# A change to a kernel

A Trainium2 kernel in raw Bass. Each change is traced through the code before it is run; then its result is given, and at the end why.

## The inputs

From the reference program:

~~~python
D_MODEL = 1024
BATCH = 1
SEQ = 1024
DEPTH = 2
N_ATTN_HEADS = 4
QK_NOPE_DIM = 128
QK_ROPE_DIM = 64
QK_HEAD_DIM = QK_NOPE_DIM + QK_ROPE_DIM
V_HEAD_DIM = 128
Q_RANK = 256
KV_RANK = 128
ATTN_WIDTH = N_ATTN_HEADS * V_HEAD_DIM
ROPE_THETA = 10000.0
Q_BLOCK = 128
CONV_CH = 512
CONV_WIDTH = 31
CONV_PAD = CONV_WIDTH // 2
D_MIX = ATTN_WIDTH + CONV_CH
IN_WIDTH = Q_RANK + KV_RANK + QK_ROPE_DIM + 2 * CONV_CH
N_EXPERTS = 16
CAPACITY_FACTOR = 2
EXPERT_FF = 1024
N_MOD = 6
EPS = 1e-6
DEPTH_2 = 1
HEAD_DIM = 64
D_A = D_MODEL // 4
D_B = 3 * D_MODEL // 8
D_C = 3 * D_MODEL // 8
D_MIX_2 = D_A + D_B + D_C
N_HEADS_A = D_A // HEAD_DIM
N_BLOCKS_B = D_B // HEAD_DIM
N_HEADS_C = D_C // HEAD_DIM
CHUNK = 128
CONV_B = 4
LRU_C = 8.0
LORA_W = 64
LORA_A = 64
LORA_G = 128
D_FF = 2816
CONV_FF = 3
LN_EPS = 1e-5
GN_EPS = 64e-5
P_A = 2 * D_A
P_B = 2 * D_B
P_C = 3 * D_C + LORA_W + LORA_A + LORA_G
P_IN = P_A + P_B + P_C
_first_inputs = second_inputs
_drawn_inputs = setup_inputs
def setup_inputs(seed=0):
    out = dict(first_inputs(seed))
    for name, value in second_inputs(seed + 1).items():
        if name != "x":
            out[name + "_2"] = value
    return out
def setup_inputs(seed=0):
    import zlib
    import numpy as np
    out = dict(_drawn_inputs(seed))
    spreads = {}
    factors = {'q_latent_g': 8.0,
     'q_head_g': 8.0,
     'k_head_g': 7.7,
     'conv_b': 3.987,
     'conv_norm_b': 7.432,
     'rwkv_k_k_2': 5.958,
     'rwkv_ln_w_2': 2.809,
     'rwkv_ln_b_2': 2.916}
    for name, (base, spread) in spreads.items():
        noise = np.random.default_rng([zlib.crc32(name.encode()), seed]).standard_normal(out[name].shape)
        drawn = base * np.exp(spread * noise) if base else spread * noise
        out[name] = __import__('jax').numpy.asarray(drawn.astype(out[name].dtype))
    for name, factor in factors.items():
        out[name] = (out[name] * factor).astype(out[name].dtype)
    return out
~~~

## The kernel

This version passes the check below. Parts that the changes do not touch are left out, as marked.

~~~python
import math
from contextlib import ExitStack, contextmanager
import numpy as np
import concourse.bass as bass
from concourse import mybir
F32 = mybir.dt.float32
BF16 = mybir.dt.bfloat16
I32 = mybir.dt.int32
U32 = mybir.dt.uint32
ALU = mybir.AluOpType
ACT = mybir.ActivationFunctionType
AX_X = mybir.AxisListType.X
P = 128
S = 1024
D = 1024
# ... lines 16 to 21 left out
HEADS, NOPE, ROPE, VD = 4, 128, 64, 128
QKD = NOPE + ROPE
Q_RANK, KV_RANK = 256, 128
# ... lines 25 to 29 left out
N_EXP, FF = 16, 1024
# ... lines 31 to 33 left out
HD = 64
D_A, D_B, D_C = D // 4, 3 * D // 8, 3 * D // 8
KA, KB, KCC = D_A // P, D_B // P, D_C // P
# ... lines 37 to 101 left out
class Core:
    def __init__(self, nc, ctx):
        def sb(name, shape, dt=F32):
            return ctx.enter_context(nc.sbuf_tensor(name, shape, dt, allow_name_mangling=True))
# ... lines 106 to 118 left out
        self.ps = ctx.enter_context(nc.psum_tensor("ps", [P, 8, HALF], F32))
    def c(self, name, n=1, rows=P):
        return self.con[0:rows, CON[name]:CON[name] + n]
# ... lines 122 to 127 left out
class Modulation:
    GATES = (2, 5)
    def __init__(self, core, b, which, w, bias, b_row, rows, slots, accs, sems):
        self.core, self.nc, self.b, self.which = core, core.nc, b, which
        self.w, self.bias, self.b_row, self.rows, self.slots, self.accs = w, bias, b_row, rows, slots, accs
# ... lines 133 to 165 left out
        nc, core, acc = self.nc, self.core, self.accs[i % len(self.accs)]
# ... lines 167 to 175 left out
    def keep(self, dve, i, bank):
        nc, core, v = self.nc, self.core, self.rows[i]
        dve.wait_ge(self.summed, i + 1)
        if v in self.GATES:
            dve.wait_ge(self.bias_loaded, 16 * self.biases)
            row = self.gate_row(v)
            nc.vector.tensor_tensor(row, row, flat(core.ps[:, bank:bank + 2, :]), ALU.add).then_inc(self.kept, 1)
# ... lines 183 to 189 left out
        self.core, self.a, self.mod = core, a, mod
# ... lines 191 to 198 left out
        core, a, mod = self.core, self.a, self.mod
# ... lines 200 to 207 left out
        nc, core = self.core.nc, self.core
# ... lines 209 to 218 left out
        nc, core, mod = self.core.nc, self.core, self.mod
# ... lines 220 to 256 left out
def root_row(core, act, t, squared, rooted):
    nc = core.nc
    act.wait_ge(squared, t + 1)
    nc.scalar.activation(core.squares[:, t:t + 1], core.squares[:, t:t + 1], ACT.Sqrt, bias=core.c("eps"),
                         scale=1.0 / D).then_inc(rooted, 1)
# ... lines 262 to 288 left out
def keep_half_act(core, act, half, banks, shift_at, turned, kept_act):
    nc = core.nc
    for k in range(0, KD, 2):
        n = KD * half + k
        act.wait_ge(turned, n + 1)
        nc.scalar.activation(core.h[:, k, half * HALF:(half + 1) * HALF], core.ps[:, banks[n % len(banks)], :], ACT.Identity,
                             bias=core.mod[:, shift_at + k:shift_at + k + 1],
                             scale=core.gain[:, k:k + 1]).then_inc(kept_act, 1)
# ... lines 297 to 307 left out
class Arenas:
    def __init__(self, nc, ctx):
        def sb(name, shape):
            return ctx.enter_context(nc.sbuf_tensor(name, shape, F32, allow_name_mangling=True))
# ... lines 312 to 334 left out
TURNS = [(n, kind) for n in range(QT) for kind in ((Q_TURN, ROPE_TURN, K_TURN, KR_TURN) if n % 2 else (Q_TURN, ROPE_TURN, K_TURN))]
# ... lines 336 to 365 left out
def mix_one(core, ar, a, l, x_in, entry, w_out_landed, mod, opening):
    nc = core.nc
    scale = 1.0 / math.sqrt(QKD)
# ... lines 369 to 389 left out
    x, y, ps, h = ar.x, ar.y, core.ps, core.h
# ... lines 391 to 394 left out
    with ExitStack() as held, stage(
# ... lines 396 to 407 left out
        def sb(name, shape):
            return held.enter_context(nc.sbuf_tensor(name, shape, F32, allow_name_mangling=True))
# ... lines 410 to 414 left out
        with nc.Block() as block:
# ... lines 416 to 433 left out
            def _(pe):
# ... lines 435 to 471 left out
                pe.wait_ge(gated, 1)
# ... lines 473 to 476 left out
                pe.wait_ge(gated, 2)
# ... lines 478 to 483 left out
                pe.wait_ge(gated, 3)
                if mod is not None:
                    mod.total(pe, 0, 4)
                    mod.total(pe, 1, 6)
                    pe.wait_ge(gated, 4)
# ... lines 489 to 492 left out
                def free(n):
                    t, i = divmod(n - len(ring), 4)
                    if n < len(ring):
                        if n == 2:
                            pe.wait_ge(gated, 4)
# ... lines 498 to 501 left out
                    elif i == R_:
                        pe.wait_ge(r_kept, t + 1)
# ... lines 504 to 520 left out
                def turn_heads(n, kind):
                    at = TURNS.index((n, kind)) - 2
                    if at >= 0:
                        had, what = TURNS[at]
# ... lines 525 to 608 left out
            def _(act):
# ... lines 610 to 627 left out
                def square_latents(t):
# ... lines 629 to 634 left out
                    nc.scalar.activation(spare[:, Q_RANK:Q_RANK + KV_RANK], ps[:, b, Q_RANK:Q_RANK + KV_RANK], ACT.Square,
                                         scale=1.0 / math.sqrt(KV_RANK), accum_out=lat_sum[:, t, 1:2]).then_inc(lat_squared, 1)
# ... lines 637 to 639 left out
                    nc.scalar.activation(lat_inv[:, t, :], lat_sum[:, t, 0:2], ACT.Sqrt, bias=core.c("eps")).then_inc(lat_rooted, 1)
                def keep_latents(t):
                    act.wait_ge(lat_turned, t + 1)
                    b = 2 + t % 2
                    for k, (dest, g) in enumerate(((cqT[:, 0], core.p1("q_latent_g", 0)), (cqT[:, 1], core.p1("q_latent_g", 1)),
                                                   (ckvT, core.p1("kv_latent_g")))):
                        nc.scalar.activation(dest[:, t * P:(t + 1) * P], ps[:, b, k * P:(k + 1) * P], ACT.Copy,
                                             scale=g).then_inc(latT_kept, 1)
# ... lines 648 to 658 left out
                for n in range(QT + 2):
# ... lines 660 to 670 left out
                    if n < QT:
# ... lines 672 to 686 left out
                        nc.scalar.activation(raw_r[:, b, :], ps[:, bank_of(n, R_), 0:HEADS * ROPE], ACT.Copy).then_inc(r_kept, 1)
# ... lines 688 to 693 left out
                        nc.scalar.activation(k_inv[:, t, :], k_inv[:, t, :], ACT.Sqrt, bias=kr_bias[:, t:t + 1],
                                             scale=1.0 / QKD).then_inc(k_rooted, 1)
                    if n >= 2:
                        act.wait_ge(head_turned, turns_to(n - 2, K_TURN))
                        nc.scalar.activation(kT[:, 0:HEADS, had * P:(had + 1) * P],
                                             ps[:, turn_bank(n - 2, K_TURN), :].rearrange("p (m n) -> p m n", m=HEADS),
                                             ACT.Copy, scale=gqk[:]).then_inc(kT_kept, 1)
                act.wait_ge(q_summed, QT)
                nc.scalar.activation(q_inv[:], q_inv[:], ACT.Sqrt, bias=core.c("eps"), scale=1.0 / QKD).then_inc(scales, 1)
                def exponentials(u):
# ... lines 704 to 708 left out
                    nc.scalar.activation(probs[:, u % 2, :], flat(ps[:, b:b + 2, :]), ACT.Exp, bias=shift[:, u:u + 1],
                                         scale=q_inv[:, t, m:m + 1], accum_out=total[:, u:u + 1]).then_inc(probs_ready, 1)
# ... lines 711 to 731 left out
            def _(dve):
                done, pieces = [0], [0]
                def tap():
# ... lines 735 to 737 left out
                    if done[0]:
                        dve.wait_ge(tapped, done[0])
# ... lines 740 to 758 left out
                def gate(j):
# ... lines 760 to 763 left out
                    nc.vector.tensor_tensor(dest, dest, flat(ps[:, b:b + 2, :]), ALU.mult).then_inc(gated, 1)
                    dve.wait_ge(gated, j + 1)
# ... lines 766 to 791 left out
                for part in range(2):
                    g = core.rope_gains[:, part * hr:(part + 1) * hr].unsqueeze(1).to_broadcast([P, QT, hr])
                    nc.vector.tensor_tensor(cosg[:, :, part, :], core.cos[:], g, ALU.mult).then_inc(tabled, 1)
                    nc.vector.tensor_tensor(sing[:, :, part, :], core.sin[:], g, ALU.mult).then_inc(tabled, 1)
# ... lines 796 to 829 left out
                def turn_q_rope(n):
                    b, c = n % 2, n % 3
                    src = raw_r[:, b, :].rearrange("p (m n) -> p m n", m=HEADS)
                    part = [qm[:, b, i, :].rearrange("p (m n) -> p m n", m=HEADS) for i in range(2)]
                    dve.wait_ge(r_kept, n + 1)
                    for i, table in enumerate((cosg, sing)):
                        g = table[:, PREP[n]].rearrange("p a n -> p (a n)").unsqueeze(1).to_broadcast([P, HEADS, ROPE])
                        nc.vector.tensor_tensor(part[i], src, g, ALU.mult).then_inc(q_mult, 1)
# ... lines 838 to 885 left out
                nc.vector.tensor_scalar(q_inv[:], q_inv[:], scale, None, ALU.mult).then_inc(scales, 1)
# ... lines 887 to 905 left out
def out_projection_one(core, ar, a, l, w_landed, affT, stored, x_in, x_rows, n_rows_out):
# ... lines 907 to 912 left out
    ps, h, ws = core.ps, core.h, ar.w_out
# ... lines 914 to 918 left out
    peak, total, bias, warm = take(QT), take(QT), take(N_EXP), take(1)
# ... lines 920 to 923 left out
    with ExitStack() as held, stage(nc, "r_loaded", "grouped", "weighed", "added", "gained", "squared", "rooted", "inverted", "normed",
# ... lines 925 to 936 left out
        with nc.Block() as block:
# ... lines 938 to 1059 left out
            def _(act):
                def root_channels(t):
                    act.wait_ge(ch_aggr, t + 1)
                    nc.scalar.activation(mv[:, t, 1:2], mv[:, t, 1:2], ACT.Sqrt, bias=core.c("eps")).then_inc(ch_rooted, 1)
                def keep_channels(m):
                    half, j = divmod(m, KC)
                    act.wait_ge(ch_back, m + 1)
                    nc.scalar.activation(ar.conv(j)[:, half * HALF:(half + 1) * HALF], ps[:, bank_of("b", m), :], ACT.Silu,
                                         bias=core.p1("conv_norm_b", j), scale=core.p1("conv_norm_g", j)).then_inc(ch_kept, 1)
# ... lines 1069 to 1078 left out
                def exponentials(g):
                    lo, hi = groups[g]
                    act.wait_ge(less_peak, g + 1)
                    nc.scalar.activation(less[:, lo:hi, :], less[:, lo:hi, :], ACT.Exp).then_inc(exp_ready, 1)
# ... lines 1083 to 1091 left out
                for t in range(3, QT):
# ... lines 1093 to 1097 left out
                    if t == 6:
                        exponentials(1)
                        act.wait_ge(tables, 2)
                        nc.scalar.activation(warm, bias[:, 0:1], ACT.Sqrt, scale=0.0).then_inc(tables, 1)
                act.wait_ge(tables, 3)
                nc.scalar.activation(warm, bias[:, 0:1], ACT.Exp, scale=0.0).then_inc(tables, 1)
                exponentials(2)
            @block.vector
            def _(dve):
# ... lines 1107 to 1133 left out
                def weigh(g):
                    lo, hi = groups[g]
                    n = hi - lo
                    each = [P, n, N_EXP]
                    dve.wait_ge(scored, hi)
                    nc.vector.tensor_reduce(peak[:, lo:hi], less[:, lo:hi, :], AX_X, ALU.max).then_inc(peak_found, 1)
# ... lines 1140 to 1143 left out
                    nc.vector.tensor_reduce(total[:, lo:hi], less[:, lo:hi, :], AX_X, ALU.add).then_inc(summed, 1)
                    dve.wait_ge(summed, g + 1)
                    nc.vector.reciprocal(total[:, lo:hi], total[:, lo:hi]).then_inc(total_ready, 1)
# ... lines 1147 to 1203 left out
def experts(core, ring, landed, mats, affT, stored, idx, gate, n_rows, x_rows, shift_at, mod, next_one):
# ... lines 1205 to 1223 left out
    with ExitStack() as held, stage(
# ... lines 1225 to 1229 left out
        def sb(name, shape, dt=F32):
            return held.enter_context(nc.sbuf_tensor(name, shape, dt, allow_name_mangling=True))
# ... lines 1232 to 1243 left out
        ps = core.ps
        listsT = ps[:, 1, 0:2 * rows].rearrange("p (a e) -> p a e", a=2)
        other = ps[:, 2, 0:2 * N_EXP].rearrange("p (a e) -> p a e", a=2)
        with nc.Block() as block:
# ... lines 1248 to 1381 left out
            def _(act):
                def keep_tokens(e):
# ... lines 1384 to 1386 left out
                    for k in range(KD):
                        nc.scalar.activation(xeT[e % 2][:, k * P:(k + 1) * P], ps[:, 6 + k // 4, (k % 4) * P:(k % 4 + 1) * P],
                                             ACT.Identity, bias=core.mod[:, shift_at + k:shift_at + k + 1],
                                             scale=core.gain[:, k:k + 1]).then_inc(xeT_kept, 1)
# ... lines 1391 to 1473 left out
QUARTER = S // 4
# ... lines 1475 to 1489 left out
        self.kkd, self.rd, self.bi, self.ki, self.vv, self.hb = (tiles(arrays[:, 3 * i * S:3 * (i + 1) * S], KCC) for i in range(6))
# ... lines 1491 to 1523 left out
        self.sq = buffer(KCC * QUARTER).rearrange("p (q n) -> p q n", q=KCC)
# ... lines 1525 to 1529 left out
        self.U, = grids(1)
        self.R, self.ST, self.tmp = (buffer(KCC * CH).rearrange("p (q n) -> p q n", q=KCC) for _ in range(3))
        late = core.h[:, 5:8, :].rearrange("p a s -> p (a s)")
        self.w_s, self.wT = (late[:, i * 512:(i + 1) * 512].rearrange("p (h n) -> p h n", h=4) for i in range(2))
# ... lines 1534 to 1549 left out
        self.gated = flat_uv[:, 2 * S:3 * S].rearrange("p (i n) -> p i n", i=2)
# ... lines 1551 to 1554 left out
def mix_two(core, z, a, x_in, w_out_landed):
    nc = core.nc
    h, ps = core.h, core.ps
# ... lines 1558 to 1569 left out
    for q in range(KCC):
        SHIFT.update({("R", q): 2 + 3 * q, ("K", q): 3 + 3 * q, ("V", q): 4 + 3 * q})
# ... lines 1572 to 1576 left out
    chunk_names = [
        "prod_ready", "at_copied", "y_masked", "y_init", "arb_made", "akk_made", "ark_made", "am_made0", "am_made1", "g_made0", "g_made1",
        "g_kept0", "g_kept1", "t_made0", "t_made1", "t_kept0", "t_kept1", "y_ready0", "y_ready1", "y_made0", "y_made1",
        "tok_ready", "tok_kept", "w_ready", "w_kept", "state_blank", "r_ready", "r_kept", "u_ready", "u_kept", "o1_ready", "o1_kept",
        "o_ready", "o_kept", "s_ready", "s_summed", "s_made",
        "w_turned", "w_masked", "v_stats", "v_aggr", "v_rooted", "v_normed", "mixed", "gated", "ya_turned", "ya_kept",
        "mean_sum", "centred", "o_squared", "var_sum", "o_rooted", "o_inverted", "o_scaled", "o_biased", "g_ready", "yc_made"]
    with ExitStack() as held, stage(nc, *names) as sems, stage(nc, *chunk_names) as chunk_sems:
# ... lines 1585 to 1589 left out
        (prod_ready, at_copied, y_masked, y_init, arb_made, akk_made, ark_made, am0, am1, gm0, gm1,
         gk0, gk1, tm0, tm1, tk0, tk1, yr0, yr1, ym0, ym1,
         tok_ready, tok_kept, w_ready, w_kept, state_blank, r_ready, r_kept, u_ready, u_kept, o1_ready, o1_kept,
         o_ready, o_kept, s_ready, s_summed, s_made,
         w_turned, w_masked, v_stats, v_aggr, v_rooted, v_normed, mixed, gated, ya_turned, ya_kept,
         mean_sum, centred, o_squared, var_sum, o_rooted, o_inverted, o_scaled, o_biased, g_ready, yc_made) = chunk_sems
        am_made, g_made, g_kept, t_made, t_kept, y_ready, y_made = (
            (am0, am1), (gm0, gm1), (gk0, gk1), (tm0, tm1), (tk0, tk1), (yr0, yr1), (ym0, ym1))
        pair_at, two_at, bank_at = {}, {}, {}
        def pair_free(key):
            what, n = key
            if what == "XR":
                return xr_kept, n + 1
            if what == "YG":
                return yg_kept, n + 1
            if what in ("gate_r", "gate_i"):
                return gates_kept, 2 * n + (1 if what == "gate_r" else 2)
            if what == "shift":
                return shifted, n + 1
            if what in ("w", "a"):
                return wa_kept, 2 * n + (1 if what == "w" else 2)
            if what == "ss":
                return ss_rooted, n + 1
            if what == "bonus":
                return bonus, n + 1
            return uv_kept, 2 * n + 2
        def two_free(key):
            what, n = key[0], key[1]
            if what == "G":
                return g_kept[n % 2], LEVELS * (n // 2) + key[2]
# ... lines 1620 to 1639 stand in the diff
            return (0, 2) if n % 2 == 0 else (2, 3)
        def by_bank(x):
            return x.rearrange("p (b q) n -> p b q n", b=2)
        def by_head(x):
            return x.rearrange("p q (h n) -> p h q n", h=2)
        def over(mask, *shape):
            for _ in shape:
                mask = mask.unsqueeze(1)
            return mask.to_broadcast([P, *shape, CH])
        def side(i):
            return slice(i * HD, (i + 1) * HD)
        def chunk(s):
            return slice(s * CH, (s + 1) * CH)
        def pair_of_chunks(j):
# ... lines 1654 to 1656 left out
        with nc.Block() as block:
            @block.tensor
            def _(pe):
                def claim_pair(*key):
                    n = len(pair_at)
                    pair_at[key] = 2 * (n % 4)
# ... lines 1663 to 1665 left out
                def project(j, *key, halves=(0, 1), entering=False):
                    b = pair_at[key] if key in pair_at else claim_pair(*key)
# ... lines 1668 to 1677 left out
                def by_corners(b, left, right):
                    for i in range(NH):
                        for corner in range(2):
                            bank = (i + corner) % 2
                            last = nc.tensor.matmul(ps[side(corner), b + bank, :], left[side(corner), side(corner)],
                                                    right[side(corner), bank * HALF:(bank + 1) * HALF], start=True, stop=True)
                    return last
                def lru_gates(k):
# ... lines 1686 to 1688 left out
                    for g, what in enumerate(("gate_r", "gate_i")):
                        by_corners(claim_pair(what, k), z.gates[:, g, k, :], lru_xc[k % 2]).then_inc(gates_ready, 1)
# ... lines 1691 to 1701 left out
                def pair_sum(what, q, ready, done):
                    pe.wait_ge(ready, q + 1)
                    by_corners(claim_pair(what, q), core.c("pair", P), t3).then_inc(done, 1)
# ... lines 1705 to 1747 left out
                def claim_two(*key):
                    n = len(two_at)
                    two_at[key] = 2 * (n % 3)
                    if n >= 3:
                        pe.wait_ge(*two_free(list(two_at)[n - 3]))
                    return two_at[key]
                def claim(*key):
                    n = len(bank_at)
                    bank_at[key] = 6 + n % 2
                    if n >= 2:
                        pe.wait_ge(*bank_free(list(bank_at)[n - 2]))
# ... lines 1759 to 1819 left out
                def state_read(s):
# ... lines 1821 to 1825 left out
                    for q in range(KCC):
                        for hd in range(2):
                            last = nc.tensor.matmul(ps[side(hd), b + hd, chunk(q)], z.kkd[side(hd), q, chunk(s)], z.ST[side(hd), q, :],
                                                    start=True, stop=True)
                    last.then_inc(r_ready, 1)
                def solve(s):
                    j, c = divmod(s, 2)
                    b = claim_two("U", s)
                    pe.wait_ge(r_kept, 2 * s + 2)
                    pe.wait_ge(t_kept[j % 2], (LEVELS + 1) * (j // 2) + LEVELS + 1)
                    for q in range(KCC):
                        for hd in range(2):
                            last = nc.tensor.matmul(ps[side(c), b + hd, chunk(q)], z.Xh[j % 2][side(hd), q, side(c)], z.R[side(hd), q, :],
                                                    start=True, stop=True)
                    last.then_inc(u_ready, 1)
                def emit(s):
                    j, c = divmod(s, 2)
                    b = claim_two("O1", s)
                    for q in range(KCC):
                        for hd in range(2):
                            last = nc.tensor.matmul(ps[side(hd), b + hd, chunk(q)], z.ST[side(hd), q, :], z.rd[side(hd), q, chunk(s)],
# ... lines 1847 to 1849 left out
                    at = bank_at["O", s]
                    pe.wait_ge(u_kept, s + 1)
                    pe.wait_ge(arb_made, j + 1)
                    pe.wait_ge(ark_made, j + 1)
                    for q in range(KCC):
                        for left, right, first in ((z.vT[j % 3], z.ARK[j % 3], True), (z.U, z.ARB[j % 3], False)):
                            for hd in range(2):
                                last = nc.tensor.matmul(ps[side(hd), at, chunk(q)], left[side(c), q, side(hd)], right[side(c), KCC * hd + q, :],
                                                        start=first, stop=not first)
                    last.then_inc(o_ready, 1)
                def state_step(s):
                    j, c = divmod(s, 2)
                    claim("S", s)
                    at = bank_at["S", s]
                    pe.wait_ge(tok_kept, 3 * j + 3)
                    for q in range(KCC):
                        for left, right, first in ((z.kiT[j % 3], z.vT[j % 3], True), (z.biT[j % 3], z.U, False)):
                            for hd in range(2):
                                last = nc.tensor.matmul(ps[side(hd), at, chunk(q)], left[side(c), q, side(hd)], right[side(c), q, side(hd)],
                                                        start=first, stop=not first)
                    last.then_inc(s_ready, 1)
                def quarter_sums(what, src, lhsT, qr, ready, n_ready, done):
                    pe.wait_ge(ready, n_ready)
                    for n in (2 * qr, 2 * qr + 1):
                        claim(what, n)
                        lo, hi = part_of(n)
                        out = ps[:, bank_at[what, n], 0:(hi - lo) * QUARTER].rearrange("p (q n) -> p q n", n=QUARTER)
                        for q in range(lo, hi):
                            last = nc.tensor.matmul(out[:, q - lo, :], lhsT(q), src(q), start=True, stop=True)
# ... lines 1879 to 1888 stand in the diff
                    if i == 0 and not late:
                        pe.wait_ge(sgu_loaded, 48)
                        claim("w_s", 0)
                        for hd in range(4):
                            last = nc.tensor.transpose(ps[:, bank_at["w_s", 0], hd * P:(hd + 1) * P], z.w_s[:, hd, :], core.c("ident", P))
                        last.then_inc(w_turned, 1)
                    if i == 1 and late:
                        pe.wait_ge(w_masked, 1)
                        pe.wait_ge(v_normed, QT + 2)
                        for hd in range(4):
                            claim("mix", hd)
                            nc.tensor.matmul(ps[:, bank_at["mix", hd], :], z.wT[:, hd, :], z.uv[:, :, D_A + hd * HD:D_A + (hd + 1) * HD],
                                             start=True, stop=True).then_inc(mixed, 1)
                    if i == 2 and not late:
                        pe.wait_ge(gated, 4)
                        for m in range(4):
                            claim("ya", m)
                            k, half = divmod(m, 2)
                            for j in range(4):
                                last = nc.tensor.transpose(ps[:, bank_at["ya", m], j * P:(j + 1) * P],
# ... lines 1909 to 1973 left out
            def _(sp):
# ... lines 1975 to 1990 left out
                for g, w in enumerate((a["lru_w_a_2"], a["lru_w_x_2"])):
                    for half in range(2):
                        side = slice(half * HD, (half + 1) * HD)
                        sp.dma_start(z.gates[side, g, :, half * HD:(half + 1) * HD],
                                     w.rearrange("(k two) i j -> two i k j", two=2)[half]).then_inc(small_loaded, 16)
                sp.dma_start(z.w2a2[0:HD, :], a["rwkv_w2_2"]).then_inc(small_loaded, 16)
                sp.dma_start(z.w2a2[HD:P, :], a["rwkv_a2_2"]).then_inc(small_loaded, 16)
# ... lines 1998 to 2004 left out
                sp.dma_start(z.w_s, a["sgu_w_2"].rearrange("h t s -> t h s")).then_inc(sgu_loaded, 16)
# ... lines 2006 to 2048 left out
            def _(act):
# ... lines 2050 to 2059 left out
                def keep_x(k):
                    act.wait_ge(grouped, 2 * k + 1)
                    nc.scalar.activation(z.xr[:, k, :], flat(pair(("XR", k))), ACT.Copy).then_inc(xr_kept, 1)
                def keep_y(k):
                    act.wait_ge(grouped, 2 * k + 2)
                    nc.scalar.activation(z.yg[:, k, :], flat(pair(("YG", k))), ACT.Gelu_apprx_tanh).then_inc(yg_kept, 1)
                def lru(k):
# ... lines 2067 to 2070 left out
                    nc.scalar.activation(r, flat(pair(("gate_r", k))), ACT.Sigmoid, bias=core.p2("lru_b_a", k)).then_inc(gates_kept, 1)
                    act.wait_ge(gates_ready, 2 * k + 2)
                    nc.scalar.activation(ig, flat(pair(("gate_i", k))), ACT.Sigmoid, bias=core.p2("lru_b_x", k)).then_inc(gates_kept, 1)
# ... lines 2074 to 2076 left out
                    nc.scalar.activation(th, r, ACT.Tanh, scale=z.lam[:, 5, k:k + 1]).then_inc(decayed, 1)
                    nc.scalar.activation(dec, r, ACT.Exp, scale=z.lam[:, 4, k:k + 1]).then_inc(decayed, 1)
                    act.wait_ge(ratio_ready, k + 2)
                    nc.scalar.activation(lru_u, lru_u, ACT.Sqrt).then_inc(lru_rooted, 1)
                def copy_shift(n):
# ... lines 2082 to 2084 left out
                    nc.scalar.activation(shifts[n], flat(pair(("shift", n))), ACT.Copy, scale=z.mu1[:, mu_of[n]:mu_of[n] + 1]).then_inc(copied, 1)
# ... lines 2086 to 2088 left out
                nc.scalar.activation(z.lam[:, 0, :], z.lam[:, 0, :], ACT.Exp, scale=-1.0).then_inc(decayed, 1)
# ... lines 2090 to 2101 left out
                nc.scalar.activation(z.wa[0:HD, :], z.wa[0:HD, :], ACT.Tanh).then_inc(acted, 1)
                act.wait_ge(shifted, SHIFT["XG"] + 1)
                nc.scalar.activation(z.xg, z.xg, ACT.Sigmoid).then_inc(acted, 1)
                def delta_inputs(q):
# ... lines 2106 to 2112 left out
                    nc.scalar.activation(t3, z.ki[:, q, :], ACT.Square, scale=core.p2("k_k", q)).then_inc(kk_squared, 1)
                    copy_shift(SHIFT["V", q])
                    act.wait_ge(wa_ready, 2 * q + 1)
                    nc.scalar.activation(t0, flat(pair(("w", q))), ACT.Sigmoid, bias=core.p2("w0", q)).then_inc(wa_kept, 1)
                    act.wait_ge(wa_ready, 2 * q + 2)
                    nc.scalar.activation(t1, flat(pair(("a", q))), ACT.Sigmoid, bias=core.p2("a0", q)).then_inc(wa_kept, 1)
                    act.wait_ge(ss_ready, q + 1)
                    nc.scalar.activation(t3, flat(pair(("ss", q))), ACT.Sqrt).then_inc(ss_rooted, 1)
                    act.wait_ge(cum_ready, q + 1)
                    nc.scalar.activation(t0, t0, ACT.Exp, scale=-DECAY).then_inc(exps, 1)
                    nc.scalar.activation(z.hb[:, q, :], t2, ACT.Exp, scale=DECAY).then_inc(exps, 1)
                    nc.scalar.activation(z.pc[:, q, :], chunks(t2)[:, :, CH - 1], ACT.Exp, scale=-DECAY).then_inc(exps, 1)
                    act.wait_ge(exps, 4 * q + 3)
                    nc.scalar.activation(t2, t2, ACT.Exp, scale=-DECAY).then_inc(exps, 1)
                for q in range(KCC):
                    delta_inputs(q)
                for t in range(QT):
                    act.wait_ge(uv_made, t + 1)
                    nc.scalar.activation(z.uv[:, t, :], pair(("uv", t // 2))[:, t % 2, :], ACT.Gelu_apprx_tanh).then_inc(uv_kept, 1)
# ... lines 2132 to 2149 left out
                def keep_tokens(j, i, what, dest, sign=1.0):
                    act.wait_ge(tok_ready, 3 * j + i)
                    nc.scalar.activation(dest[j % 3], one_bank((what, j)), ACT.Copy, scale=sign).then_inc(tok_kept, 1)
                def keep_key_values(j):
                    act.wait_ge(w_ready, j + 1)
                    if j >= 2:
                        act.wait_ge(r_kept, 4 * (j - 1))
                    nc.scalar.activation(by_bank(z.W[j % 2]), two(("W", j)), ACT.Copy).then_inc(w_kept, 1)
                def keep_solved(s):
                    rows = side(s % 2)
                    act.wait_ge(u_ready, s + 1)
                    nc.scalar.activation(by_head(z.U)[rows], two(("U", s))[rows], ACT.Copy).then_inc(u_kept, 1)
                def keep_state_out(s):
                    act.wait_ge(o1_ready, s + 1)
                    for hd in range(2):
                        nc.scalar.activation(z.rd[side(hd), :, chunk(s)], two(("O1", s))[side(hd), hd], ACT.Copy).then_inc(o1_kept, 1)
                def square_out(qr):
# ... lines 2167 to 2179 stand in the diff
                        nc.scalar.activation(z.mv[:, :, 1], z.mv[:, :, 1], ACT.Sqrt, bias=core.c("ln_eps")).then_inc(v_rooted, 1)
                    if i == 2 and not late:
                        for m in range(4):
                            act.wait_ge(ya_turned, m + 1)
                            k, half = divmod(m, 2)
                            nc.scalar.activation(z.y_a[k][:, half * HALF:(half + 1) * HALF], ps[:, bank_at["ya", m], :], ACT.Copy).then_inc(ya_kept, 1)
                    qr, odd = divmod(i - 4, 2)
                    if 0 <= qr < 3 and not odd:
                        if late:
                            root_out(qr)
                        else:
                            square_out(qr)
                for i in range(PAIRS + 2):
                    new, old, s = i, i - 1, 2 * (i - 2)
                    has_new, has_old, has_s = new < PAIRS, 0 <= old < PAIRS, s >= 0
# ... lines 2195 to 2226 left out
            def _(dve):
# ... lines 2228 to 2300 left out
                def add_bonus(q):
                    dve.wait_ge(bonus_ready, q + 1)
                    nc.vector.tensor_tensor(z.hb[:, q, :], z.vv[:, q, :], flat(pair(("bonus", q))), ALU.mult).then_inc(bonus, 1)
                def delta_inputs(q):
                    kk, rd, bi, ki, hb = (m[:, q, :] for m in (z.kkd, z.rd, z.bi, z.ki, z.hb))
# ... lines 2306 to 2326 left out
                    nc.vector.scalar_tensor_tensor(t3, rd, core.p2("r_k", q), ki, ALU.mult, ALU.mult).then_inc(bonus_in, 1)
# ... lines 2328 to 2332 left out
                    after(nc.vector.tensor_tensor(rd, rd, t2, ALU.mult))
# ... lines 2334 to 2343 left out
                def add_key_values(s):
# ... lines 2345 to 2347 left out
                    for hd in range(2):
                        nc.vector.tensor_tensor(z.R[side(hd)], two(("R", s))[side(hd), hd], by_bank(z.W[j % 2])[side(hd), c], ALU.add).then_inc(r_kept, 1)
                def add_out(s):
                    o = z.rd[:, :, chunk(s)]
                    dve.wait_ge(o1_kept, 2 * s + 2)
                    dve.wait_ge(o_ready, s + 1)
                    nc.vector.tensor_tensor(o, o, one_bank(("O", s), CH), ALU.add).then_inc(o_kept, 1)
                def state(s):
                    dve.wait_ge(s_ready, s + 1)
                    nc.vector.tensor_tensor(z.tmp, one_bank(("S", s), CH), z.ST, ALU.add).then_inc(s_summed, 1)
                    dve.wait_ge(s_summed, s + 1)
                    nc.vector.tensor_tensor(z.ST, z.tmp, z.pc[:, :, s:s + 1].to_broadcast([P, KCC, CH]), ALU.mult).then_inc(s_made, 1)
                def first_of_inverse(j):
                    p, n = j % 2, j // 2
                    dve.wait_ge(prod_ready, 3 * j + 1)
                    if n:
                        dve.wait_ge(t_made[p], (LEVELS + 1) * n)
                    nc.vector.tensor_tensor(by_head(z.Y[p]), two(("A", j)), over(core.c("first", CH), 2, KCC), ALU.mult).then_inc(y_masked, 1)
                def mask_reads(j):
                    upper = over(core.c("upper", CH), 2, KCC)
                    dve.wait_ge(at_copied, j + 1)
                    nc.vector.tensor_tensor(by_bank(z.ARB[j % 3]), two(("BI", j), P, CH), over(core.c("minus_upper", CH), 2, KCC), ALU.mult).then_inc(arb_made, 1)
                    dve.wait_ge(prod_ready, 3 * j + 3)
# ... lines 2371 to 2382 stand in the diff
                def scale_out(qr):
                    cols = slice(qr * QUARTER, (qr + 1) * QUARTER)
                    for q in range(KCC):
                        o = z.rd[:, q, cols]
                        dve.wait_ge(o_inverted, KCC * qr + q + 1)
                        nc.vector.scalar_tensor_tensor(o, o, core.p2("ln_w", q), z.sq[:, q, :], ALU.mult, ALU.mult).then_inc(o_scaled, 1)
                    for q in range(KCC):
                        o = z.rd[:, q, cols]
                        dve.wait_ge(o_scaled, KCC * qr + q + 1)
                        nc.vector.scalar_tensor_tensor(o, o, core.p2("ln_b", q), z.hb[:, q, cols], ALU.add, ALU.add).then_inc(o_biased, 1)
                def gate_out(qr):
                    cols = slice(qr * QUARTER, (qr + 1) * QUARTER)
                    dve.wait_ge(o_biased, KCC * (qr + 1))
                    for m in (2 * qr, 2 * qr + 1):
                        lo, hi = part_of(m)
                        dve.wait_ge(g_ready, m + 1)
                        out = h[:, 5 + lo:5 + hi, cols]
                        nc.vector.tensor_tensor(out, z.rd[:, lo:hi, cols],
                                                ps[:, bank_at["g", m], 0:(hi - lo) * QUARTER].rearrange("p (q n) -> p q n", n=QUARTER),
                                                ALU.mult).then_inc(yc_made, 1)
# ... lines 2403 to 2422 left out
                def fill(i, late):
                    if i == 0 and not late:
                        dve.wait_ge(w_turned, 1)
                        nc.vector.tensor_tensor(z.wT, ps[:, bank_at["w_s", 0], :].rearrange("p (h t) -> p h t", h=4),
                                                core.c("causal", P).unsqueeze(1).to_broadcast([P, 4, P]), ALU.mult).then_inc(w_masked, 1)
# ... lines 2428 to 2431 left out
                    if i == 1 and late:
                        for hd in range(4):
                            u = z.uv[:, :, hd * HD:(hd + 1) * HD]
                            dve.wait_ge(mixed, hd + 1)
                            nc.vector.scalar_tensor_tensor(u, ps[:, bank_at["mix", hd], :].rearrange("p (t n) -> p t n", t=QT), z.b_s[:, hd:hd + 1], u,
                                                           ALU.add, ALU.mult).then_inc(gated, 1)
# ... lines 2438 to 2485 left out
def second_half(core, z, a, w_landed, x_in, x_rows, out):
    nc = core.nc
    ps, h = core.ps, core.h
# ... lines 2489 to 2499 left out
    with stage(nc, "grouped", "weighed", "added", "gained", "squared", "rooted", "inverted", "normed", "turned", "kept_act", "kept_dve",
# ... lines 2501 to 2503 left out
        (grouped, weighed, added, gained, squared, rooted, inverted, normed, turned, kept_act, kept_dve,
         x_loaded, stored, up0, up1, edges, product_ready, gate_kept, tapped, silu_ready, hid_made,
         x_again, row_loaded, w_used, summed, gated, out_added, out_squared, out_rooted, out_inverted, out_normed, out_stored) = sems[:-groups]
        down_landed = sems[-groups:]
        up_landed = (up0, up1)
        with nc.Block() as block:
# ... lines 2510 to 2552 left out
            def _(pe):
# ... lines 2554 to 2591 left out
                for half in range(NH):
                    for t in range(QT):
                        if half:
                            pe.wait_ge(gated, t + 1)
# ... lines 2596 to 2611 left out
            def _(act):
# ... lines 2613 to 2622 left out
                for j in range(KF):
# ... lines 2624 to 2629 left out
                    nc.scalar.activation(cv, cv, ACT.Silu, bias=core.p2("ffn_conv_b", j)).then_inc(silu_ready, 1)
# ... lines 2631 to 2638 left out
            def _(dve):
# ... lines 2640 to 2683 left out
                for n in range(NH * QT):
# ... lines 2685 to 2692 left out
                    nc.vector.tensor_tensor(z.gated[:, n % 2, :], ps[:, t, :], core.gate2[:, cols], ALU.mult).then_inc(gated, 1)
                    dve.wait_ge(gated, n + 1)
                    nc.vector.tensor_tensor(last_x[:, t, cols], last_x[:, t, cols], z.gated[:, n % 2, :], ALU.add).then_inc(out_added, 1)
# ... lines 2696 to 2702 left out
        core = Core(nc, ctx)
# ... lines 2704 to 2713 left out
def block_one(core, a, l, x_in, n_rows, x_rows, choice):
# ... lines 2715 to 2731 left out
    with ExitStack() as held:
# ... lines 2733 to 2735 left out
        side = held.enter_context(nc.sbuf_tensor("w_mod", [P, 6, D], F32, allow_name_mangling=True))
        landed = held.enter_context(stage(nc, *[f"w{i}" for i in range(PIECES)]))
        sems = held.enter_context(stage(nc, *Modulation.names(4)))
        mod = modulation_of(core, a, l + 1, tuple(range(N_MOD)), [side[:, i, :] for i in range(4)], [side[:, 4 + i, :] for i in range(2)], sems)
# ... lines 2740 to 2806 left out
~~~

## The check

Each version is built for the chip and then run in the instruction-level simulator with its race detector on. The run must end, and the outputs must be finite and agree with the reference within bounds. A version can fail by a data race, a semaphore race, a deadlock, NaN or inf, wrong values, a read of memory that it has not written, or a refusal by the build. The simulator fills memory that was never written with NaN and refuses most reads of bytes that still belong to an earlier tile.

## Change 1, to the kernel above

~~~diff
--- before.py
+++ after.py
@@ -1620,20 +1620,25 @@
             if what == "Y":
                 return y_made[n % 2], LEVELS * (n // 2) + key[2]
             return {"A": (y_masked, n + 1), "BI": (arb_made, n + 1), "KI": (ark_made, n + 1), "W": (w_kept, n + 1),
-                    "R": (r_kept, 2 * n + 2), "U": (u_kept, n + 1), "O1": (o1_kept, 2 * n + 2)}[what]
+                    "R": (r_kept, 2 * n + 2), "U": (u_kept, n + 1), "O1": (o1_kept, 2 * n + 2),
+                    "mean": (centred, 2 * n + 2), "var": (o_rooted, 2 * n + 2)}[what]
         def bank_free(key):
             what, n = key[0], key[1]
             if what == "T":
                 return t_kept[n % 2], (LEVELS + 1) * (n // 2) + key[2] + 1
             return {"O": (o_kept, n + 1), "S": (s_summed, n + 1),
                     "Tv": (tok_kept, 3 * n + 1), "Tki": (tok_kept, 3 * n + 2), "Tbi": (tok_kept, 3 * n + 3),
-                    "w_s": (w_masked, 1), "mix": (gated, n + 1), "ya": (ya_kept, n + 1), "mean": (centred, n + 1),
-                    "var": (o_rooted, n + 1), "g": (yc_made, n + 1)}[what]
+                    "w_s": (w_masked, 1), "mix": (gated, n + 1), "ya": (ya_kept, n + 1), "g": (yc_made, n + 1)}[what]
         def pair(key):
             return ps[:, pair_at[key]:pair_at[key] + 2, :]
         def two(key, n=CH, at=0):
             b = two_at[key]
             return ps[:, b:b + 2, 0:KCC * n].rearrange("p b (q n) -> p b q n", q=KCC)[:, :, :, at:at + CH]
+        def head_sum(key, i):
+            b = two_at[key]
+            return ps[:, b:b + 2, 0:QUARTER] if i == 0 else ps[:, b:b + 2, QUARTER:QUARTER + P]
+        def head_part(x, i):
+            return x[:, 0:2, :] if i == 0 else x[:, 2, :].rearrange("p (b n) -> p b n", b=2)
         def one_bank(key, n=P):
             return ps[:, bank_at[key], 0:KCC * n].rearrange("p (q n) -> p q n", q=KCC)
         def part_of(n):
@@ -1879,10 +1884,21 @@
                         last.then_inc(done, 1)
                 def cols_of(qr):
                     return slice(qr * QUARTER, (qr + 1) * QUARTER)
+                def head_sums(what, x, qr, ready, n_ready, done):
+                    pe.wait_ge(ready, n_ready)
+                    b = claim_two(what, qr)
+                    for n, part in ((QUARTER, lambda bank: x[:, bank, :]), (QUARTER // 2, lambda bank: x[:, 2, bank * P:(bank + 1) * P])):
+                        lo = 0 if n == QUARTER else QUARTER
+                        for i in range(2):
+                            for corner in range(2):
+                                bank = (i + corner) % 2
+                                last = nc.tensor.matmul(ps[side(corner), b + bank, lo:lo + n], core.c("pair", P)[side(corner), side(corner)],
+                                                        part(bank)[side(corner)], start=True, stop=True)
+                        last.then_inc(done, 1)
                 def means(qr):
-                    quarter_sums("mean", lambda q: z.rd[:, q, cols_of(qr)], lambda q: core.c("pair", P), qr, o_kept, 4 * qr + 4, mean_sum)
+                    head_sums("mean", z.rd[:, :, cols_of(qr)], qr, o_kept, 4 * qr + 4, mean_sum)
                 def variances(qr):
-                    quarter_sums("var", lambda q: z.sq[:, q, :], lambda q: core.c("pair", P), qr, o_squared, 2 * qr + 2, var_sum)
+                    head_sums("var", z.sq, qr, o_squared, 2 * qr + 2, var_sum)
                 def out_gates(qr):
                     quarter_sums("g", lambda q: z.xg[:, cols_of(qr)], lambda q: z.g2[:, q * P:(q + 1) * P], qr, o_biased, KCC * (qr + 1), g_ready)
                 def fill(i, late):
@@ -2167,13 +2183,14 @@
                     for n in (2 * qr, 2 * qr + 1):
                         lo, hi = part_of(n)
                         act.wait_ge(centred, n + 1)
+                        if n % 2 == 0 and qr:
+                            act.wait_ge(o_scaled, KCC * qr)
                         nc.scalar.activation(z.sq[:, lo:hi, :], z.rd[:, lo:hi, qr * QUARTER:(qr + 1) * QUARTER], ACT.Square).then_inc(o_squared, 1)
                 def root_out(qr):
-                    for n in (2 * qr, 2 * qr + 1):
-                        lo, hi = part_of(n)
-                        act.wait_ge(var_sum, n + 1)
-                        nc.scalar.activation(z.sq[:, lo:hi, :], ps[:, bank_at["var", n], 0:(hi - lo) * QUARTER].rearrange("p (q n) -> p q n", n=QUARTER),
-                                             ACT.Sqrt, bias=core.c("gn_eps"), scale=1.0 / HD).then_inc(o_rooted, 1)
+                    for i in range(2):
+                        act.wait_ge(var_sum, 2 * qr + i + 1)
+                        nc.scalar.activation(head_part(z.sq, i), head_sum(("var", qr), i), ACT.Sqrt,
+                                             bias=core.c("gn_eps"), scale=1.0 / HD).then_inc(o_rooted, 1)
                 def fill(i, late):
                     if i == 1 and not late:
                         act.wait_ge(v_aggr, QT)
@@ -2371,12 +2388,10 @@
                     nc.vector.tensor_tensor(by_bank(z.AKK), two(("KI", j), P), over(core.c("strict", CH), 2, KCC), ALU.mult).then_inc(akk_made, 1)
                     nc.vector.tensor_tensor(by_bank(z.ARK[j % 3]), two(("KI", j), P, CH), upper, ALU.mult).then_inc(ark_made, 1)
                 def centre(qr):
-                    for m in (2 * qr, 2 * qr + 1):
-                        lo, hi = part_of(m)
-                        o = z.rd[:, lo:hi, qr * QUARTER:(qr + 1) * QUARTER]
-                        dve.wait_ge(mean_sum, m + 1)
-                        nc.vector.scalar_tensor_tensor(o, ps[:, bank_at["mean", m], 0:(hi - lo) * QUARTER].rearrange("p (q n) -> p q n", n=QUARTER),
-                                                       -1.0 / HD, o, ALU.mult, ALU.add).then_inc(centred, 1)
+                    for i in range(2):
+                        o = head_part(z.rd[:, :, qr * QUARTER:(qr + 1) * QUARTER], i)
+                        dve.wait_ge(mean_sum, 2 * qr + i + 1)
+                        nc.vector.scalar_tensor_tensor(o, head_sum(("mean", qr), i), -1.0 / HD, o, ALU.mult, ALU.add).then_inc(centred, 1)
                 def invert(qr, q):
                     dve.wait_ge(o_rooted, 2 * qr + 2)
                     nc.vector.reciprocal(z.sq[:, q, :], z.sq[:, q, :]).then_inc(o_inverted, 1)
~~~

### Trace

1. The diff, in order.
   - `two_free` gains `"mean": (centred, 2 * n + 2)` and `"var": (o_rooted, 2 * n + 2)`. `bank_free` loses both. The sums move from single banks 6 and 7 to two-bank slots in banks 0 to 5.
   - `head_sum` and `head_part` are new views, over PSUM columns 0:256 or 256:384 of both banks and over q 0:2 or q 2 of an SBUF tile.
   - `head_sums` is a new PE routine: eight matmuls, two increments of `done`. `means` and `variances` call it.
   - `square_out` gains a wait on `o_scaled` at `KCC * qr` for qr > 0.
   - `root_out` and `centre` read the new views, still two increments each per quarter.

2. Shapes. QUARTER is 256 and KCC is 3. `head_sum(key, 0)` is [P, 2, 256] and `head_part(x, 0)` is `x[:, 0:2, :]`, also [P, 2, 256]. For i = 1 the PSUM view is columns 256:384 of two banks, [P, 2, 128], and `x[:, 2, :]` split with b=2 is [P, 2, 128]. PE writes `lo:lo + n` = 0:256 from `x[:, bank, :]`, then 256:384 from `x[:, 2, bank * P:(bank + 1) * P]`. Bank maps to q first, then to a half of q = 2. The views agree, and 384 fp32 columns fit the 512 of a bank.

3. Does the smaller matmul give the same sum? `by_corners` already multiplies by `core.c("pair", P)` using only the two diagonal 64-by-64 blocks, for "ss" and "bonus". The 1/HD scale in `centre` and `root_out` matches a sum over 64 rows of one head. For corner 1, lhsT, rhs and output all begin at partition 64. Values are sound, as far as the block form of that constant is established by its other use.

4. Do PE writes collide among themselves? The order is corner 0 to bank b, corner 1 to b+1, corner 0 to b+1, corner 1 to b. Corner 0 occupies partitions 0:64 and corner 1 64:128, so the two row tiles never meet in one bank and quadrant. Every matmul has `start=True, stop=True`. The second group's start clears written bits over the bank's quadrants, but no later matmul accumulates on the first group's columns, and the data stay. No wrong sum comes from that.

5. Semaphore counts. For qr = 0, `mean_sum` becomes 1 after columns 0:256 and 2 after columns 256:384; `centre` waits on 1 and then 2. For qr = 2 the waits are 5 and 6; for qr = 3 they are 7 and 8. `centred` reaches 2 at the end of quarter 0 and 8 at the end of quarter 3, matching `2 * n + 2`. `o_rooted` likewise. `square_out` waits `centred` at `n + 1`, giving 1 and 2 for q 0:2 and q 2: the same parts as before, because `part_of` splits (0, 2) and (2, 3).

6. The added wait in `square_out`. For qr = 1 it needs `o_scaled` at 3, and `scale_out(0)` supplies 3. For qr = 3 it needs 9, supplied by quarters 0 to 2. It protects `z.sq`, which `scale_out` reads and `Square` overwrites. Whether ACT reaches it before DVE can reach the matching `scale_out` depends on the DVE schedule, which is left out. The same holds for the new claims in the ring of three: whether some claim three places later waits on a consumer placed too late cannot be settled from the printed lines.

7. In-place use of `z.sq`. `root_out` with i = 0 writes `z.sq[:, 0:2, :]` after `var_sum` shows that the first four matmuls are done. The second four read only `x[:, 2, ...]`. The byte ranges are disjoint. `invert` waits `o_rooted` at `2 * qr + 2`. No overlap in SBUF.

8. Slots against earlier holders. `claim_two(what, qr)` waits the release of the claim three before it, and 2 * (n % 3) gives banks 0, 2 or 4. A later claimant waits the full `2 * n + 2`, so both readers finish before reuse. This closes the reuse question, but not the access inside one claim.

9. Can PE write a bank while DVE reads it? Take qr = 0 with the claim at some b.
   - PE issues four matmuls to columns 0:256 of banks b and b+1, the last carrying `mean_sum` to 1. With no wait between, it issues four more to columns 256:384 of the same banks b and b+1.
   - DVE meets `dve.wait_ge(mean_sum, 2 * qr + i + 1)` with value 1 and starts `scalar_tensor_tensor` on `ps[:, b:b+2, 0:256]`, all 128 partitions, so every quadrant of both banks.
   - Nothing makes PE wait for `centred` before its second four, and DVE's first read does not wait for 2.
   The bytes differ, but the bank and quadrants are the same. The Trainium skill's page on PSUM states that a TensorE write and a VectorE read of one bank and quadrant at once raise `PSUM_COLLISION`, even at disjoint columns, and asks that guards go by bank.

10. Did the earlier code have this overlap? There, `claim(what, n)` was made for each n, and `bank_at[key] = 6 + n % 2` alternated, so the second part was written to the other bank while the first was read. That separation is what the change removes. In `lru_gates` too, each early-signalled part has its own pair by `claim_pair`.

11. The variance path repeats it: `root_out` on ACT waits `var_sum` at `2 * qr + 1` and reads columns 0:256 of both banks while PE is free to write columns 256:384 there. The same page includes ScalarE reads in the collision.

12. Operand rules. `centre` takes one PSUM input and one SBUF input on VectorE, fp32. `root_out` reads PSUM and writes SBUF on ScalarE. PE reads SBUF at partitions 0 and 64. All are legal, so a refusal has no support here.

13. Weighing. The unordered access in step 9 arises in every quarter, first at `means(0)`, with the variance path as a second instance. Deadlock through the ring or the `o_scaled` wait stays possible, since deciding schedule lines are left out, but nothing printed closes a cycle. The forecast is a PSUM bank conflict between TensorE writes and the VectorE read in `centre`; the main doubt is whether the detector judges by bank or only by bytes.

Verdict before the run: it fails with a data race (chance of passing: 24 in 100).

### Result

The version failed with a data race.

~~~text
PsumBankConflict: PSUM bank conflict (core 0): DVE READ(ps) and the earlier PE WRITE(ps) both use PSUM bank 2, partitions 0-31, and nothing orders them: the earlier instruction is PE instruction #6138 and engine DVE is only synchronized with PE instructions through #6137.
Prior Instruction I-15004 :  PE Matmult out=[dt.float32@ps_set+1280:[[4096, 64], [1, 128]]] in=[dt.float32@arena_two_set+5120:[[37056, 64], [1, 128]], dt.float32@con_50_set+256:[[1316, 64], [1, 64]]] start_tensor_calc=True stop_tensor_calc=True tile_size=(64, 64) tile_position=(0, 0) 
Current Instruction I-17900 : DVE TensorScalarPtr wait:S[mean_sum]>=1 out=[dt.float32@arena_two_set+3072:[[37056, 128], [1024, 2], [1, 256]]] in=[dt.float32@ps_set+1024:[[4096, 128], [512, 2], [1, 256]], -0.015625, dt.float32@arena_two_set+3072:[[37056, 128], [1024, 2], [1, 256]]] op0=AluOpType.mult reverse0=False op1=AluOpType.add reverse1=False apply_transpose=False is_tensor_scalar_addr=False is_scalar_tensor_tensor=True is_tensor_tensor_scan=False negate_second_output=False  update:S[centred]++1
~~~

## Trying a fix

Step 9 found it. PE #6138 writes `ps` from 1280, column 256 of bank 2 and the first matmul of the second group, while `centre` reads from 1024 on `mean_sum>=1`, synchronized only through #6137. Step 11's `var_sum` wait has the same slip; both need both groups counted.

~~~diff
--- before.py
+++ after.py
@@ -2189,5 +2189,5 @@
                 def root_out(qr):
                     for i in range(2):
-                        act.wait_ge(var_sum, 2 * qr + i + 1)
+                        act.wait_ge(var_sum, 2 * qr + 2)
                         nc.scalar.activation(head_part(z.sq, i), head_sum(("var", qr), i), ACT.Sqrt,
                                              bias=core.c("gn_eps"), scale=1.0 / HD).then_inc(o_rooted, 1)
@@ -2391,5 +2391,5 @@
                     for i in range(2):
                         o = head_part(z.rd[:, :, qr * QUARTER:(qr + 1) * QUARTER], i)
-                        dve.wait_ge(mean_sum, 2 * qr + i + 1)
+                        dve.wait_ge(mean_sum, 2 * qr + 2)
                         nc.vector.scalar_tensor_tensor(o, head_sum(("mean", qr), i), -1.0 / HD, o, ALU.mult, ALU.add).then_inc(centred, 1)
                 def invert(qr, q):
~~~

Both reads now follow all eight matmuls, and the next claimant of the banks waits for both reads. PE issues its second four without a wait on a reader, so the larger counts close no new cycle. The risk left is a deadlock that the race hid: the ring of three or the `o_scaled` wait against left-out schedule lines. A pass is likely. Chance of passing: 85 in 100.

The patched version passed the check.

The pass confirms that waiting for both groups of matmuls removes the conflict, and that neither the ring of three nor the `o_scaled` wait deadlocks in this check; the patched version was not run on a chip. It is a cure: the reads give up only their overlap with the second four matmuls, which was the fault. The `var_sum` hunk was not tested alone. The first of the two increments in `head_sums` now releases no reader by itself; by the printed code, dropping it, so that only the last of the eight matmuls signals, and waiting for `qr + 1` in both readers would order the reads the same way.

## Why change 1 failed

The deciding rule is on the Trainium skill's PSUM page: a TensorE write and a VectorE or ScalarE access must not be in one bank and 32-partition quadrant at once, even at disjoint columns. In the passing kernel, `claim(what, n)` gave the two parts different banks, by `6 + n % 2`, and reuse waited on `bank_free`.

On a chip the same overlap, whenever the two coincide in time, raises `PSUM_COLLISION` and can return wrong data.

The trace in hindsight. The forecast before the run was right, and step 9 decided it. Its main doubt in step 13, bank or bytes, is settled: the check judges by bank.

Step 6 rested on left-out schedule lines, and step 3 partly on another use of the constant. The patched version keeps the ring of three, the `o_scaled` wait and the block sums, so its pass settles both doubts for the check.

Step 11's variance path was never run to a report of its own. The patched version has neither overlap, since `root_out` also waits for `2 * qr + 2`.

To carry over. When sums that used separate PSUM banks are packed into column ranges of the same banks, check that the semaphore count releasing the first reader covers the last matmul of the packed sums into the banks and quadrants it reads, not just the last one into its columns, or that the later matmuls wait for that reader.
